# Two transformer layers: latent and windowed attention, squared-ReLU MLPs

A Trainium2 kernel in Tile, and a series of changes to it. Each change is traced through the code, then its result is given.

The kernel runs two layers over 512 tokens of width 1024: latent attention (pool `mla`) with an MLP (`mlp0`), then windowed attention with sinks (`swa`) with an MLP (`mlp1`). Most fp32 operands of matmuls are split into a high and a low F32R tile, and `three` pairs them for three matmuls on TensorE into PSUM, which has six `mm` and two `tr` banks. Each MLP is cut into four blocks, and each block replaces its up product, and each but the last its down product, by seven products of quarter sums, taken in the order that `FIRST_STEPS`, `STEPS` and `LAST_STEPS` give. Weights come as one stream: `prep` and `prepare` split entries ahead, most of them into four `wh` and four `wl` slots, up to `state["hold"]`, and `weights` hands them out in order. Data dependencies and slot releases order the rest, while `pe` keeps matmuls and most sync DMAs in program order.

## The inputs

The reference program's inputs, by name, type and shape:

~~~text
x: float32 [1, 512, 1024]
mla_w_in: float32 [1, 1024, 704]
mla_g_q: float32 [1, 384]
mla_g_kv: float32 [1, 256]
mla_w_uq: float32 [1, 384, 8, 192]
mla_w_uk: float32 [1, 256, 8, 128]
mla_w_uv: float32 [1, 256, 8, 128]
mla_w_o: float32 [1, 1024, 1024]
kv_w_shared: float32 [1024, 512]
swa_w_q: float32 [1, 1024, 1024]
swa_sinks: float32 [1, 16]
swa_w_o: float32 [1, 1024, 1024]
rel_bias: float32 [32, 16]
mlp_w_up: float32 [2, 1024, 4096]
mlp_w_down: float32 [2, 4096, 1024]
ln_mix_g: float32 [2, 1024]
ln_mix_b: float32 [2, 1024]
ln_mlp_g: float32 [2, 1024]
ln_mlp_b: float32 [2, 1024]
~~~

## The kernel

This version passes the check below. Parts that the changes do not touch are left out, as marked.

~~~python
import math
from contextlib import ExitStack
import numpy as np
import concourse.bass as bass
from concourse import mybir
F32 = mybir.dt.float32
F32R = mybir.dt.float32r
AF = mybir.ActivationFunctionType
ALU = mybir.AluOpType
PSUM = bass.MemoryType.PSUM
DRAM = bass.MemoryType.DRAM
P = 128
D = 1024
S = 512
NT = S // P
KD = D // P
QR, KVR = 384, 256
H = 8
NOPE, ROPE = 128, 64
FF = 4096
NFF = 4
SQH, SKVH, SHD = 16, 4, 64
GRP = SQH // SKVH
ALPHA = math.sqrt(2.0)
MLA_SCALE = (NOPE + ROPE) ** -0.5
SWA_SCALE = SHD ** -0.5
NEG = -3.0e38
LN_EPS, RMS_EPS = 1e-5, 1e-6
BANDW = 384
POOL_O, POOL_SO = (0, 2), (0, 1, 2)
WARM = 10
ON_POOL = ("w_h", "w_o", "w_sq", "w_so")
STEPS = "U'1 D5 U'2 D3 U'5 D6 D7 U'3 D4 U'6 U'7 U'4 D'1 D'2"
FIRST_STEPS, LAST_STEPS = "U'1 U'2 U'5 U'3 U'6 U'7 U'4 D'1 D'2", "U'1 D5 U'2 D3 U'5 D6 D7 U'3 U'6 U'7 U'4 D4"
AHEAD_S, AHEAD_B = 3, 2
C_MASK, C_COS, C_SIN = 0, 512, 768
C_ALL = 1024
def build(tc, nc, io, out):
    with ExitStack() as top:
        cp = top.enter_context(tc.tile_pool(name="cp", bufs=1))
        wp = top.enter_context(tc.tile_pool(name="wp", bufs=1))
        xp = top.enter_context(tc.tile_pool(name="xp", bufs=1))
        sp = top.enter_context(tc.tile_pool(name="sp", bufs=1))
        ps = top.enter_context(tc.tile_pool(name="ps", bufs=1, space=PSUM))
        dr = top.enter_context(tc.tile_pool(name="dr", bufs=1, space=DRAM))
        n_names = [0]
        lo, hi = slice(0, 64), slice(64, 128)
        def nm(s):
            n_names[0] += 1
            return f"{s}_{n_names[0]}"
        def bank(cols=512, tag="mm", bufs=6):
            return ps.tile([P, cols], F32, tag=tag, bufs=bufs, name=nm(tag), padded_shape=[P, 512])
        def tbank():
            return bank(512, "tr", 2)
        def f32(ap):
            return ap.bitcast(F32)
        def split(dst_h, dst_l, src, engine=None, keep=False):
            high = nc.scalar.activation(dst_h, src, AF.Copy)
            if keep:
                pe(high)
            low = (engine or nc.vector).tensor_sub(dst_l, src, f32(dst_h))
            if pinned[0] and engine in (None, nc.vector):
                pe(low)
            return high, low
        def behind(pair):
            both = ExitStack()
            for ins in pair or ():
                both.enter_context(tc.issue_after(ins.ins))
            return both
        def pe(ins):
            tc.keep_in_program_order(ins)
        pinned = [False]
        def pin(ins):
            if pinned[0]:
                pe(ins)
        def group(dst, pairs, first=True, last=True, **kw):
            for i, (st, mv) in enumerate(pairs):
                pe(nc.tensor.matmul(
                    dst, st, mv, start=first and i == 0, stop=last and i == len(pairs) - 1, **kw
                ))
        def three(sh, sl, mh, ml):
            return [(sh, mh), (sh, ml), (sl, mh)]
        stream, off_ring = [], []
        fetchers, at_hand, fetched = {}, {}, set()
        def tiles_of_weights(aside=None):
            if aside:
                return aside()
            wh = wp.tile([P, 1024], F32R, tag="wh", bufs=4, name=nm("wh"))
            wl = wp.tile([P, 1024], F32R, tag="wl", bufs=4, name=nm("wl"))
            return wh, wl
        def raw_tile():
            return wp.tile([P, 1024], F32, tag="raw", bufs=2, name=nm("raw"))
# ... lines 93 to 106 left out
            def fetch(raw):
                at_hand[index] = raw
                fetched.add(index)
                pe(nc.sync.dma_start(raw[:, : ap.shape[-1]], ap))
# ... lines 111 to 113 left out
        def aside_of(i):
            mp = mlp_pool[0]
            if i == 3:
                return [mp.tile([P, 1024], F32R, tag=tag, bufs=1, name=nm("w_" + tag)) for tag in ("a11", "a21")]
            tag, bufs = (("fac", 3), ("quada", 1), ("quadb", 1))[i]
            pair = mp.tile([P, 2, 1024], F32R, tag=tag, bufs=bufs, name=nm("w_" + tag))
            return pair[:, 0], pair[:, 1]
        mlp_pool = [None]
        def queue_seven(name, key, chunk):
            quads = {}
            def half(a, jp):
                if a not in quads:
                    if (key, a) == ("U", "a"):
                        quads[a] = xp.tile([P, 4, 512], F32, tag="xt", bufs=8, name=nm("wq"))
                    elif (key, a) == ("U", "b"):
                        quads[a] = xtok.tile([P, 4, 512], F32, tag="gb", bufs=1, name=nm("wq"))
                    else:
                        quads[a] = mlp_pool[0].tile([P, 4, 512], F32, tag="quad" + a, bufs=1, name=nm("wq"))
                return quads[a][:, 2 * jp : 2 * jp + 2, :]
            def flat(ap):
                return ap.rearrange("p a b -> p (a b)")
# ... lines 135 to 141 left out
            def loaded(a, jp, at, *more, aside=None):
                pe(nc.sync.dma_start(half(a, jp), chunk(*at, jp)))
                return grown(a, jp, *more, aside=aside)
# ... lines 145 to 159 left out
            def add(n, asides=(None, None)):
                for jp, aside in enumerate(asides):
                    make = (lambda jp=jp, aside=aside: of[n](jp, aside)) if aside else (lambda jp=jp: of[n](jp))
                    stream.append((name, make))
                    off_ring.append(aside is not None)
            return add
        def steps_of():
            rows = [(-1, FIRST_STEPS)] + [(q, STEPS) for q in range(NFF - 2)] + [(NFF - 2, LAST_STEPS)]
            for q, row in rows:
                for x in row.split():
                    yield x[0], q + ("'" in x), int(x[-1])
# ... lines 171 to 185 left out
        def mlp_stream(l):
            holds.append(len(stream) + 1)
            def up(q):
                return lambda r, c, jp: io["up"][
                    l, q * 8 + 4 * c + 2 * jp : q * 8 + 4 * c + 2 * jp + 2, :, r * 512 : (r + 1) * 512
                ].rearrange("c p x -> p c x")
            def down(q):
                return lambda r, c, jp: io["down"][l, q * 8 + 4 * c + 2 * (1 - r) + jp].rearrange(
                    "p (a b) -> p a b", a=2
                )
# ... lines 196 to 218 left out
        AHEAD = 4
        def prep(i, *pieces):
            name, make = stream[i]
            ready[i] = (name, *make(*pieces))
        def prepare(n):
            state["hold"] += n
            while state["next"] < state["hold"]:
                prep(state["next"])
                state["next"] += 1
        def weights(name):
            i = state["at"]
            state["at"] += 1
            while state["next"] < len(stream):
                on_ring = len([j for j in range(i, state["next"] + 1) if not off_ring[j]])
                if on_ring > AHEAD or state["next"] >= state["hold"] or (off_ring[state["next"]] and mlp_pool[0] is None):
                    break
                prep(state["next"])
                state["next"] += 1
            got, wh, wl = ready.pop(i)
            assert got == name
            return wh, wl
        def xt_pair():
            hs = [xp.tile([P, 4, S], F32R, tag="xt", bufs=8, name=nm("xth")) for _ in range(2)]
            ls = [xp.tile([P, 4, S], F32R, tag="xt", bufs=8, name=nm("xtl")) for _ in range(2)]
            return hs, ls
        class Feat:
            def __init__(self):
                self.hs, self.ls = xt_pair()
            def h(self, k, cols=slice(0, S)):
                return self.hs[k // 4][:, k % 4, cols]
            def l(self, k, cols=slice(0, S)):
                return self.ls[k // 4][:, k % 4, cols]
            def turn(self, t):
                turn_tokens(t, self)
        zeros = cp.tile([P, P + 512], F32R, name="zeros")
# ... lines 254 to 257 left out
        xraw = [xp.tile([P, 4, S], F32, tag="xt", bufs=8, name=nm("xraw")) for _ in range(2)]
        def load_x(k, n):
            at = k // 4, slice(k % 4, k % 4 + n)
            src = xraw[at[0]][:, at[1], :]
            pe(nc.sync.dma_start(src, io["xT"][:, k : k + n, :]))
            split(x0.hs[at[0]][:, at[1], :], x0.ls[at[0]][:, at[1], :], src)
        state["hold"] = len(stream)
        prep(0, 2, lambda j: load_x(j, 1))
        spare = [xp.tile([P, 2, 1024], F32, tag="xt", bufs=8, name=nm("spare")) for _ in range(2)]
        for kp in range(1, 4):
            load_x(2 * kp, 2)
            if kp > 1:
                fetchers[kp](spare[0][:, kp - 2, :])
            prep(kp)
        for i in range(4, 8):
            fetchers[i](spare[1][:, i - 4, :] if i < 6 else raw_tile())
        state["next"] = 4
        ident = cp.tile([P, P], F32, name="ident")
        pe(nc.sync.dma_start(ident, io["ident"]))
        gq = cp.tile([P, 3], F32, name="gq")
        pe(nc.sync.dma_start(gq, io["g_q"]))
        gkv = cp.tile([P, 2], F32, name="gkv")
        pe(nc.sync.dma_start(gkv, io["g_kv"]))
        sink = cp.tile([P, SQH], F32, name="sink")
        pe(nc.sync.dma_start(sink, io["sinks"].partition_broadcast(P)))
        relb = cp.tile([33, SQH], F32, name="relb")
# ... lines 284 to 286 left out
        half = cp.tile([P, 1], F32, name="half")
        nc.gpsimd.memset(half, -0.5)
        sink8 = cp.tile([P, SQH], F32, name="sink8")
        nc.vector.tensor_scalar(sink8, sink, 8.0, None, ALU.mult)
        def rsqrt_of(v):
            r = sp.tile([P, 1], F32, tag="rs", bufs=8, name=nm("rs"))
            nc.gpsimd.tensor_tensor(r, v, half, ALU.pow)
            return r
        xs = [None] * NT
        def load_gb(g, b):
            gb = xtok.tile([P, 2, D], F32, tag="gb", bufs=1, name=nm("gb"))
            pe(nc.sync.dma_start(gb[:, 0, :], g.partition_broadcast(P)))
            pe(nc.sync.dma_start(gb[:, 1, :], b.partition_broadcast(P)))
            return gb
        def layer_norm(t, gb, dst):
            x = xs[t]
            mv = sp.tile([P, 2], F32, tag="mv", bufs=4, name=nm("mv"))
            pin(nc.vector.bn_aggr(mv, stats[t]))
            stats[t] = None
            v = sp.tile([P, 1], F32, tag="v", bufs=8, name=nm("v"))
            pin(nc.vector.tensor_scalar(v, mv[:, 1:2], LN_EPS, None, ALU.add))
            r = rsqrt_of(v)
            pin(nc.vector.scalar_tensor_tensor(x, x, mv[:, 0:1], gb[:, 0, :], ALU.subtract, ALU.mult))
            n = 2 if dst is None and t == NT - 1 else 1
            for i in range(n):
                c = slice(i * D // n, (i + 1) * D // n)
                pin(nc.vector.scalar_tensor_tensor(x[:, c], x[:, c], r, gb[:, 1, c], ALU.mult, ALU.add))
                if dst is None:
                    nc.sync.dma_start(out[t * P : (t + 1) * P, c], x[:, c])
        def turn_tokens(t, dst):
            tk = slice(t * P, (t + 1) * P)
            for n in range(2):
                pt = tbank().rearrange("p (a b) -> p a b", a=4)
                for a in range(4):
                    k = n * 4 + a
                    pe(nc.tensor.transpose(pt[:, a, :], xs[t][:, k * P : (k + 1) * P], ident))
                split(dst.hs[n][:, :, tk], dst.ls[n][:, :, tk], pt)
        class Pair:
            def __init__(self, hs, ls):
                self.hs, self.ls = hs, ls
            def h(self, k, cols):
                return self.hs[k // 4][:, k % 4, cols]
            def l(self, k, cols):
                return self.ls[k // 4][:, k % 4, cols]
        class TokMajor:
            def __init__(self, src, evac, name):
                self.src, self.evac, self.name = src, evac, name
                self.w, self.b, self.done = [], {}, set()
            def group(self, b, t, kp, w, cols=slice(0, 512)):
                tk = slice(t * P, (t + 1) * P)
                wh, wl = w
                for kk in range(2):
                    k, c = 2 * kp + kk, slice(kk * 512 + cols.start, kk * 512 + cols.stop)
                    group(b, three(self.src.h(k, tk), self.src.l(k, tk), wh[:, c], wl[:, c]), k == 0, k == 7)
            def part(self, t, kp):
                while len(self.w) <= kp:
                    self.w.append(weights(self.name))
                if t not in self.b:
                    self.b[t] = bank()
                self.group(self.b[t], t, kp, self.w[kp])
                self.done.add((t, kp))
                if kp == 3:
                    self.evac(t, slice(0, 512), self.b[t])
            def finish(self, gb=None, dst=None, early=None):
                for kp in range(4):
                    for t in range(NT):
                        if (t, kp) not in self.done:
                            self.part(t, kp)
                if gb is not None:
                    gb = gb()
                    ws = [weights(self.name) for _ in range(4)]
                    for t in range(NT):
                        n = 2 if dst is None and t == NT - 1 else 1
                        for i in range(n):
                            c = slice(i * 512 // n, (i + 1) * 512 // n)
                            b = bank(512 // n)
                            for kp in range(4):
                                self.group(b, t, kp, ws[kp], c)
                            pinned[0] = early
                            with tc.high_priority():
                                self.evac(t, slice(512 + c.start, 512 + c.stop), b)
                            pinned[0] = False
                        pinned[0] = early
                        with tc.high_priority():
                            layer_norm(t, gb, dst)
                        if early:
                            prepare(early[t])
                        pinned[0] = False
                        if dst is not None and t in (1, 2):
                            with tc.high_priority():
                                dst.turn(t - 1)
                else:
                    bs = [bank() for _ in range(NT)]
                    for kp in range(4):
                        w = weights(self.name)
                        for t in range(NT):
                            self.group(bs[t], t, kp, w)
                    for t in range(NT):
                        self.evac(t, slice(512, D), bs[t])
        def run_steps(units, ahead, scores, turn, mix, fill, per, lag, rest):
            total = sum(f[0] for f in fill)
            n, spent, at = len(units), 0.0, 0
            for u in range(-ahead, n):
                if u + ahead < n:
                    scores(*units[u + ahead])
                target = total * (u + ahead + 1) / (n + ahead)
                while at < len(fill) and (spent < target or fill[at][1] <= u) and fill[at][2] <= u:
                    fill[at][3]()
                    spent += fill[at][0]
                    at += 1
                if u < 0:
                    continue
                turn(*units[u])
                if u >= lag and (u - lag) % per == per - 1:
                    mix(units[u - lag][0])
            for f in fill[at:]:
                f[3]()
            for f in rest:
                f()
            for u in range(n, n + lag):
                if (u - lag) % per == per - 1:
                    mix(units[u - lag][0])
        stats = [None] * NT
        def count(t, c):
            n = 256 if t == NT - 1 else 512
            if stats[t] is None:
                stats[t] = sp.tile([P, D // n, 6], F32, tag="bn", bufs=4, name=nm("bn"), padded_shape=[P, 4, 6])
            for i in range(c.start // n, c.stop // n):
                pin(nc.vector.bn_stats(stats[t][:, i, :], xs[t][:, i * n : (i + 1) * n]))
        def add_scaled(t, c, b):
            pin(nc.vector.scalar_tensor_tensor(xs[t][:, c], xs[t][:, c], ALPHA, b, ALU.mult, ALU.add))
        def add_plain(t, c, b):
            nc.vector.tensor_add(xs[t][:, c], b, xs[t][:, c])
        def add_scaled_last(t, c, b):
            add_scaled(t, c, b)
            count(t, c)
        def add_last(t, c, b):
            add_plain(t, c, b)
            count(t, c)
        def feat_major(src, w, dst, cols=slice(0, S), ks=range(KD)):
            wh, wl = w
            for k in ks:
                kc = slice(k * P, (k + 1) * P)
                group(dst, three(wh[:, kc], wl[:, kc], src.h(k, cols), src.l(k, cols)), k == 0, k == KD - 1)
        def begin(src, chunks):
            state["hold"] = len(stream)
            ws = [weights(name) for name, _ in chunks]
            for half_ in range(2):
                cols = slice(half_ * 256, half_ * 256 + 256)
                for i, (_, evac) in enumerate(chunks):
                    b = bank(256)
                    early = half_ == 0 and i == len(chunks) - 1
                    feat_major(src, ws[i], b, cols, range(4))
                    if early:
                        with tc.high_priority():
                            src.turn(NT - 1)
                    feat_major(src, ws[i], b, cols, range(4, KD))
                    evac(cols, b)
                    if half_ == 0 and i == 1:
                        with tc.high_priority():
                            src.turn(NT - 2)
        class Factors:
            def __init__(self, mp):
                self.mp = mp
            def scratch(self):
                return self.mp.tile([P, 4, 256], F32, tag="uv", bufs=3, name=nm("uv"))
            def sum(self, n, a11, a12, a21, a22):
                if n == 5:
                    self.a = self.scratch()
                    nc.vector.tensor_sub(self.a, a21, a22)
                    return self.a
                if n == 3:
                    nc.vector.tensor_sub(self.a, self.a, a11)
                    self.b = self.scratch()
                    nc.vector.tensor_add(self.b, a12, self.a)
                    return self.b
                if n == 7:
                    nc.vector.tensor_sub(self.b, a11, a21)
                    return self.b
                return {1: a11, 2: a12, 4: a22, 6: self.a if n == 6 else None}[n]
        class XFactors(Factors):
            def __init__(self, mp):
                super().__init__(mp)
                self.tiles = {}
                self.xf = [None] * 2
            def part(self, n, p):
                at = {1: (0, 0), 2: (0, 1), 5: (1, 0), 3: (1, 1), 6: (2, 0), 7: (2, 1), 4: (3, p)}[n]
                tile = (at[0], p if n != 4 else 0)
                if tile not in self.tiles:
                    self.tiles[tile] = xp.tile([P, 2, 4, 256], F32R, tag="xt", bufs=8, name=nm(("xth", "xtl")[p]))
                return self.tiles[tile][:, at[1]]
            def turn(self, t):
                half_, tk = t // 2, slice(t % 2 * P, (t % 2 + 1) * P)
                if t % 2 == 0:
                    self.xf[half_] = self.mp.tile([P, 2, 4, 256], F32R, tag="fac", bufs=3, name=nm("xf"))
                pts = []
                for n in range(2):
                    pt = tbank().rearrange("p (a b) -> p a b", a=4)
                    pts.append(pt)
                    for a in range(4):
                        k = n * 4 + a
                        pe(nc.tensor.transpose(pt[:, a, :], xs[t][:, k * P : (k + 1) * P], ident))
                    if half_ == 0:
                        split(self.part(n + 1, 0)[:, :, tk], self.part(n + 1, 1)[:, :, tk], pt)
                    nc.scalar.activation(f32(self.xf[half_][:, n, :, tk]), pt, AF.Copy)
                if half_ == 1:
                    if t % 2 == 0:
                        self.a = self.scratch()
                    nc.vector.tensor_sub(self.a[:, :, tk], pts[0], f32(self.xf[1][:, 1, :, tk]))
                    split(self.part(5, 0)[:, :, tk], self.part(5, 1)[:, :, tk], self.a[:, :, tk], keep=True)
                if t == NT - 1:
                    state["hold"] = len(stream)
                    quarters = [f32(self.xf[i][:, n]) for i in range(2) for n in range(2)]
                    first = split(self.part(3, 0), self.part(3, 1), self.sum(3, *quarters))
                    with behind(first):
                        for n in (6, 7, 4):
                            split(self.part(n, 0), self.part(n, 1), self.sum(n, *quarters))
                    state["first"] = first
        def mlp(src, gb, dst, mp):
            u2 = [mp.tile([P, 512], F32, name=nm("u2")) for _ in range(2)]
            lows, highs = slice(0, 512), slice(512, D)
            own_bank = {1: 1, 2: 1, 5: 5, 7: 7, 4: 7, 6: 6}
            def take(t, c, b):
                nc.vector.tensor_sub(xs[t][:, c], xs[t][:, c], b)
            class Block:
                def __init__(self, q):
                    self.q = q
                    self.g = {}
                    self.banks = {}
                    self.down = Factors(mp)
                    self.fac = {}
                def bank(self, key, i):
                    if (key, i) not in self.banks:
                        self.banks[key, i] = tbank() if key == ("U", 6) else bank()
                    return self.banks[key, i]
                def quarter(self, name):
                    if name not in self.g:
                        self.g[name] = mp.tile([P, 4, 256], F32, tag=name, bufs=1, name=nm(name))
                    return self.g[name]
# ... lines 526 to 543 left out
                def up_out(self, n, i):
                    pairs = slice(2 * i, 2 * i + 2)
                    of = lambda key: self.banks[("U", key), i].rearrange("p (a b) -> p a b", a=2)
                    done = None
                    if n == 1:
                        if i == 0:
                            self.u = self.down.scratch()
                        nc.scalar.activation(self.u[:, pairs], of(1), AF.Copy)
                    elif n == 2:
                        nc.scalar.activation(self.quarter("a12")[:, pairs], of(1), AF.Relu)
                        if i == 1:
                            nc.scalar.activation(self.g["a12"], self.g["a12"], AF.Square)
                    elif n == 6:
                        if i == 0:
                            self.v = self.down.scratch()
                        nc.vector.tensor_add(self.u[:, pairs], of(6), self.u[:, pairs])
                        nc.vector.tensor_sub(self.v[:, pairs], of(5), self.u[:, pairs])
# ... lines 561 to 565 left out
                    elif n == 4:
                        done = "a22"
                        nc.vector.tensor_add(self.quarter(done)[:, pairs], of(7), self.u[:, pairs])
                    if done and i == 1:
                        nc.scalar.activation(self.g[done], self.g[done], AF.Relu)
                        nc.scalar.activation(self.g[done], self.g[done], AF.Square)
                def factor(self, n, quad=False):
                    if quad:
                        f = mp.tile([P, 2, 4, 256], F32R, tag="quada", bufs=1, name=nm("fac"))
                    else:
                        f = mp.tile([P, 2, 4, 256], F32R, tag="fac", bufs=3, name=nm("fac"))
                    g = [self.g.get(a) for a in ("a11", "a12", "a21", "a22")]
                    split(f[:, 0], f[:, 1], g[2] if n == 0 else self.down.sum(n, *g))
                    self.fac[n] = f
                def down_(self, n):
                    w = [weights("down") for _ in range(2)]
                    f = self.fac.pop(n)
                    key = {3: 5}.get(n) or own_bank[n]
                    for t in range(2):
                        tk = slice(t * P, (t + 1) * P)
                        b = self.bank(("D", key), t)
                        for m in range(4):
                            wh, wl = w[m // 2]
                            c = slice(m % 2 * 512, (m % 2 + 1) * 512)
                            group(
                                b, three(f[:, 0, m, tk], f[:, 1, m, tk], wh[:, c], wl[:, c]),
                                n not in (2, 3, 4) and m == 0, m == 3, skip_group_check=True,
                            )
                        add = add_scaled if self.q == 0 else add_plain
                        if n == 1 and self.q == 0:
                            nc.vector.tensor_copy(u2[t], b)
                        elif n in (1, 6):
                            nc.vector.tensor_add(u2[t], b, u2[t])
                        elif n == 2:
                            add(t, lows, b)
                        elif n == 5:
                            add(2 + t, highs, b)
                        elif n == 3:
# ... lines 604 to 606 left out
                        elif n == 4:
                            add(2 + t, lows, b)
            blocks = [Block(q) for q in range(NFF)]
            steps = list(steps_of())
# ... lines 611 to 616 left out
            for i, (which, q, n) in enumerate(steps):
                if which == "U":
                    blocks[q].up(n)
                else:
                    blocks[q].down_(n)
                    if (q, n) == (NFF - 2, 6):
                        for t in range(2):
                            take(t, highs, u2[t])
                            take(2 + t, highs, u2[t])
                            add_plain(2 + t, lows, u2[t])
                for q_, n_ in sorted(at.get(i, ()), key=lambda x: [y[2] for y in steps if y[0] == "D" and y[1] == x[0]].index(x[1])):
                    blocks[q_].factor(n_)
            b = blocks[NFF - 1]
            b.factor(2)
            b.factor(1)
            b.factor(4)
            b.factor(0, True)
            class Hidden:
                def h(self, k, cols):
                    return self.of(0, k, cols)
                def l(self, k, cols):
                    return self.of(1, k, cols)
                def of(self, p, k, cols):
                    n = ((2, 1), (4, 0))[cols.start // 256][k // 4]
                    return b.fac[n][:, p, k % 4, cols.start % 256 : cols.start % 256 + P]
            if dst is not None:
                state["hold"] = first_sq
            TokMajor(Hidden(), add_last, "down").finish(gb, dst, dst and (0, 0, 0, 1))
        ed = dr.tile([SQH, BANDW], F32, name="ed")
        band = dr.tile([SQH, P, 256], F32, name="band")
        with tc.tile_pool(name="mla", bufs=1) as mp:
            const = mp.tile([P, C_ALL], F32, name="const")
            with tc.issue_after(small.ins):
                nc.sync.dma_start(const, io["const"])
            cmask = const[:, C_MASK : C_MASK + 512]
            cos = const[:, C_COS : C_COS + 256].rearrange("p (t d) -> p t d", t=NT)
            sin = const[:, C_SIN : C_SIN + 256].rearrange("p (t d) -> p t d", t=NT)
            ckv_h = mp.tile([P, 2, S], F32R, name="ckv_h")
            ckv_l = mp.tile([P, 2, S], F32R, name="ckv_l")
            khh = mp.tile([P, S], F32R, name="khh")
            kll = mp.tile([P, S], F32R, name="kll")
            cq_h = mp.tile([P, 3, S], F32R, name="cq_h")
            cq_l = mp.tile([P, 3, S], F32R, name="cq_l")
            qrot = mp.tile([P, NT, 512], F32, name="qrot")
            def scratch():
                return mp.tile([P, 512], F32, tag="p", bufs=4, name=nm("p"))
            def normed(b, n):
                junk = scratch()
                ss = sp.tile([P, 1], F32, tag="ss", bufs=4, name=nm("ss"))
                nc.scalar.activation(junk[:, :n], b[:, :n], AF.Square, accum_out=ss)
                v = sp.tile([P, 1], F32, tag="v", bufs=8, name=nm("v"))
                nc.vector.tensor_scalar(v, ss, 1.0 / n, RMS_EPS, ALU.mult, ALU.add)
                r = rsqrt_of(v)
                c = scratch()
                nc.vector.tensor_scalar(c[:, :n], b[:, :n], r, None, ALU.mult)
                return c
            def normed_t(nrm, fs, g, dst_h, dst_l):
                for f in fs:
# ... lines 675 to 680 left out
                    )
            def rope(dst, src, t, n, other):
                s = src.rearrange("p (h d) -> p h d", h=n)
                d = dst.rearrange("p (h d) -> p h d", h=n)
                w = other.rearrange("p (h d) -> p h d", h=n)
                cb = cos[:, t : t + 1, :].broadcast_to([P, n, 64])
                nc.vector.tensor_mul(d, s, cb)
                for a, b in ((0, 32), (32, 0)):
                    sb = sin[:, t : t + 1, a : a + 32].broadcast_to([P, n, 32])
                    nc.vector.tensor_mul(w[:, :, a : a + 32], s[:, :, b : b + 32], sb)
                nc.vector.tensor_add(dst, dst, other)
            kr2 = [mp.tile([P, NT, P], F32, tag=("kh", "kl")[a], bufs=2, name=nm("kr2")) for a in range(2)]
            def rot_key(t, b):
                kr = sp.tile([P, 2, 64], F32, tag="kr", bufs=2, name=nm("kr"))
# ... lines 695 to 756 left out
            def values_in():
                v_h.append(xp.tile([P, NT, S], F32R, tag="xt", bufs=8, name=nm("vh")))
                v_l.append(xp.tile([P, NT, S], F32R, tag="xt", bufs=8, name=nm("vl")))
# ... lines 760 to 768 left out
            def head_keys(h):
                heads[h]["w"] = wh, wl = weights("w_h")
                kh = mp.tile([P, S], F32R, tag="kh", bufs=2, name=nm("kh"))
                kl = mp.tile([P, S], F32R, tag="kl", bufs=2, name=nm("kl"))
# ... lines 773 to 778 left out
            def head_queries(h):
                wh, wl = heads[h]["w"]
                qh = mp.tile([P, S], F32R, tag="qh", bufs=2, name=nm("qh"))
                ql = mp.tile([P, S], F32R, tag="ql", bufs=2, name=nm("ql"))
                b = bank()
                for r in range(3):
                    cc = slice(256 + r * P, 256 + (r + 1) * P)
                    group(b, three(wh[:, cc], wl[:, cc], cq_h[:, r, :], cq_l[:, r, :]), r == 0, r == 2)
                split(qh, ql, b)
                heads[h]["q"] = qh, ql
            def pair_rotary(hp):
# ... lines 790 to 792 left out
                for j, (own, other) in enumerate(((lo, hi), (hi, lo))):
                    qr = mp.tile([P, S], F32R, tag="qr", bufs=3, name=nm("qr"))
# ... lines 795 to 815 left out
            oh = [xp.tile([P, 4, S], F32R, tag="xt", bufs=8, name=nm("oh")) for _ in range(2)]
            ol = [xp.tile([P, 4, S], F32R, tag="xt", bufs=8, name=nm("ol")) for _ in range(2)]
            def scores(h, i):
# ... lines 819 to 829 left out
                if i == 0:
                    for name in ("mx", "nb", "sm", "ri"):
                        a[name] = sp.tile([P, NT], F32, tag=name, bufs=3, name=nm(name))
# ... lines 833 to 846 left out
            def turn(h, i):
                a = heads[h]
                if i == 0:
                    a["pt"] = [
                        mp.tile([P, NT, S], F32R, tag=f"pt{part}", bufs=2, name=nm("pt")) for part in range(2)
                    ]
                p = a["p", i]
                pt = tbank()
                for kb in range(i + 1):
                    pe(nc.tensor.transpose(pt[:, kb * P : (kb + 1) * P], p[:, kb * P : (kb + 1) * P], ident))
                c = slice(i * P, (i + 1) * P)
                pth, ptl = a["pt"]
                split(
                    pth[:, : i + 1, c], ptl[:, : i + 1, c], pt[:, : (i + 1) * P].rearrange("p (a b) -> p a b", b=P)
                )
            def mix(h):
# ... lines 863 to 872 left out
                split(oh[h // 4][:, h % 4, :], ol[h // 4][:, h % 4, :], b)
            proj = TokMajor(Pair(oh, ol), add_scaled_last, "w_o")
            w1 = []
            def values_first():
                w1.append(weights("w_uv"))
                values_in()
            fill = []
            for h in range(2, H):
                if h == 4:
                    fill.append((0, 99, -9, values_first))
                    for t in range(NT):
                        fill.append((1.3, 17, -9, lambda t=t: values(w1[0], t)))
                fill.append((1.3, 4 * h - AHEAD_S - 1, -9, lambda h=h: head_keys(h)))
                if h % 2 == 0:
                    fill.append((0.9, 4 * h - AHEAD_S - 1, -9, lambda h=h: pair_rotary(h // 2)))
                fill.append((2.0, 4 * h - AHEAD_S - 1, -9, lambda h=h: head_queries(h)))
            for t in range(2):
                for kp in range(3):
                    fill.append((1.3, 99, max(8 * kp + 10, 29 * t), lambda t=t, kp=kp: proj.part(t, kp)))
            pair_rotary(0)
            head_keys(1)
            head_queries(1)
            run_steps([(h, i) for h in range(H) for i in range(NT)], AHEAD_S, scores, turn, mix, fill, NT, 2,
                      [lambda kp=kp: proj.part(2, kp) for kp in range(2)])
        xtok = top.enter_context(tc.tile_pool(name="xtok", bufs=1))
        for t in range(NT):
            xs[t] = xtok.tile([P, D], F32, tag="x", bufs=NT, name=nm("x"))
            pe(nc.sync.dma_start(xs[t], io["x"][t * P : (t + 1) * P, :]))
        gb = lambda: load_gb(io["ln_mix_g"][0], io["ln_mix_b"][0])
        x2 = Feat()
        with tc.tile_pool(name="mlp0", bufs=1) as mp:
            mlp_pool[0] = mp
            state["hold"] = holds[0]
            x1 = XFactors(mp)
            proj.finish(gb, x1, (0, 2, 1, 2))
            mlp(x1, lambda: load_gb(io["ln_mlp_g"][0], io["ln_mlp_b"][0]), x2, mp)
        mlp_pool[0] = None
        with tc.tile_pool(name="swa", bufs=1) as mp:
            khh = [mp.tile([P, S], F32R, name=nm("skh")) for _ in range(SKVH)]
            kll = [mp.tile([P, S], F32R, name=nm("skl")) for _ in range(SKVH)]
            def keys(m, cols, b):
                for a, (own, other) in enumerate(((lo, hi), (hi, lo))):
                    j = 2 * m + a
                    for to in (own, other):
                        nc.scalar.activation(khh[j][to, cols], b[own, :], AF.Copy)
                        nc.vector.tensor_sub(kll[j][to, cols], b[own, :], f32(khh[j][own, cols]))
            vv = mp.tile([P, NT, SKVH, P], F32R, name="vv")
# ... lines 920 to 930 left out
            oh = [xp.tile([P, 4, S], F32R, tag="xt", bufs=8, name=nm("oh")) for _ in range(2)]
            ol = [xp.tile([P, 4, S], F32R, tag="xt", bufs=8, name=nm("ol")) for _ in range(2)]
            bias = [None] * 8
            def load_bias(m):
                bias[m] = mp.tile([P, 2, 256], F32, tag="bias", bufs=2, name=nm("bias"))
                nc.sync.dma_start(bias[m], band[2 * m : 2 * m + 2].rearrange("h i j -> i h j"))
            qs = [None] * SQH
            qb = [None] * 8
            def queries(m, part):
                if part == 0:
                    qb[m] = (weights("w_sq"), bank())
                w, b = qb[m]
                feat_major(x2, w, b, ks=range(4 * part, 4 * part + 4))
# ... lines 944 to 946 left out
            def query_parts(m, cols, b):
                if qs[2 * m] is None:
                    qs[2 * m : 2 * m + 2] = [mp.tile([P, S], F32R, tag="q", bufs=4, name=nm("q")) for _ in range(2)]
# ... lines 950 to 955 left out
            def scores(h, _):
                j = h // GRP
                q = qs[h]
                nb = sp.tile([P, NT], F32, tag="nb", bufs=3, name=nm("nb"))
                sm = sp.tile([P, NT], F32, tag="sm", bufs=3, name=nm("sm"))
                ri = sp.tile([P, NT], F32, tag="ri", bufs=3, name=nm("ri"))
# ... lines 962 to 982 left out
                p = mp.tile([P, NT, 256], F32, tag="p", bufs=3, name=nm("p"))
# ... lines 984 to 996 left out
            def turn(h, _):
                p = ps_of[h]
                pth = mp.tile([P, NT, 256], F32R, tag="pth", bufs=2, name=nm("pth"))
                ptl = mp.tile([P, NT, 256], F32R, tag="ptl", bufs=2, name=nm("ptl"))
                for k2 in range(2):
                    pt = tbank().rearrange("p (a b) -> p a b", a=2)
                    for a in range(2):
                        kb = 2 * k2 + a
                        pe(nc.tensor.transpose(pt[:, a, 0:P], p[:, kb, P:256], ident))
                        if kb + 1 < NT:
                            pe(nc.tensor.transpose(pt[:, a, P:256], p[:, kb + 1, 0:P], ident))
                    if k2 == 0:
                        split(pth[:, 0:2, :], ptl[:, 0:2, :], pt)
                    else:
                        flat = lambda z: z.rearrange("p a b -> p (a b)")
                        c = slice(512, 512 + 384)
                        split(flat(pth)[:, c], flat(ptl)[:, c], flat(pt)[:, 0:384])
                pts[h] = pth, ptl
            ob = [None] * 8
            def mix(h):
                m, a, j = h // 2, h % 2, h // GRP
                if a == 0:
                    ob[m] = mp.tile([P, S], F32, tag="o", bufs=2, name=nm("o"))
# ... lines 1020 to 1022 left out
                for kb in range(NT):
                    w = 256 if kb + 1 < NT else P
                    group(
                        b[:, kb * P : kb * P + w],
                        [(vv[:, kb, j, :], pth[:, kb, :w]), (vv[:, kb, j, :], ptl[:, kb, :w])],
                        kb == 0, kb == NT - 1, skip_group_check=True,
                    )
                low = mp.tile([64, S], F32, tag="low", bufs=2, name=nm("low"))
                nc.scalar.activation(low, b[hi, :], AF.Copy)
                nc.vector.tensor_add(o[(lo, hi)[a], :], b[lo, :], low)
                if a == 1:
                    split(oh[m // 4][:, m % 4, :], ol[m // 4][:, m % 4, :], o, nc.gpsimd)
            proj = TokMajor(Pair(oh, ol), add_scaled_last, "w_so")
            fill = []
            for m in range(1, 8):
                for part in range(2):
                    fill.append((2.6, 2 * m - AHEAD_B - 3 + part, -9, lambda m=m, part=part: queries(m, part)))
                if m == 1:
                    for t in range(1, NT):
                        fill.append((2.6, 0, -9, lambda t=t: values(t)))
            for t in range(2):
                for kp in range(3):
                    fill.append((1.3, 99, (11, 14)[t] + kp, lambda t=t, kp=kp: proj.part(t, kp)))
            load_bias(0)
            begin(
                x2,
                [("w_k", lambda cols, b, m=m: keys(m, cols, b)) for m in range(2)]
                + [("w_sq", lambda cols, b: query_parts(0, cols, b))],
            )
            values(0)
            run_steps([(h, 0) for h in range(SQH)], AHEAD_B, scores, turn, mix, fill, 1, 1,
                      [lambda kp=kp: proj.part(2, kp) for kp in range(2)])
        gb = lambda: load_gb(io["ln_mix_g"][1], io["ln_mix_b"][1])
        with tc.tile_pool(name="mlp1", bufs=1) as mp:
            mlp_pool[0] = mp
            state["hold"] = holds[1]
            x3 = XFactors(mp)
            proj.finish(gb, x3, (0, 2, 1, 2))
            mlp(x3, lambda: load_gb(io["ln_mlp_g"][1], io["ln_mlp_b"][1]), None, mp)
def _const_block():
    c = np.zeros((P, C_ALL), np.float32)
# ... lines 1064 to 1081 left out
    for col in range(BANDW):
        if valid[col]:
            oh[bucket[col], col] = 8.0
        else:
            oh[32, col] = NEG
    return c, oh
def _feat_chunks(w):
    k, m = w.shape
    return w.reshape(k // P, P, m // P, P).transpose(2, 1, 0, 3).reshape(m // P, P, -1)
def _tok_chunks(w):
    k, n = w.shape
    a = w.reshape(k // 256, 2, P, n // 512, 512).transpose(3, 0, 2, 1, 4)
    return a.reshape(n // 512 * (k // 256), P, 1024)
def _pairs(w):
    k, n = w.shape
    return w.reshape(k // 256, 2, P, n).transpose(0, 2, 1, 3).reshape(k // 256, P, 2 * n)
def kernel(**inputs):
# ... lines 1099 to 1147 left out
    for name, v in host.items():
        v = np.ascontiguousarray(v)
        arrays[f"in_{name}"] = v
        io[name] = nc.dram_tensor(f"in_{name}", v.shape, F32, kind="ExternalInput").ap()
    out = nc.dram_tensor("out_0", (S, D), F32, kind="ExternalOutput").ap()
# ... lines 1153 to 1157 left out
~~~

## The check

Each version is built for the chip and then run in the instruction-level simulator with its race detector on. The run must end, and the outputs must be finite and agree with the reference within bounds. A version can fail by a data race (a PSUM bank conflict among them), a semaphore race, a deadlock, NaN or inf, wrong values, a read of memory that it has not written, or a refusal by the build. The simulator fills memory that was never written with NaN and refuses most reads of bytes that still belong to an earlier tile. Tile gives a tile its slot at its first write; tiles of one tag take their slots in the order in which the code first writes them, while other ready work may be reordered; a deadlock over slots is found when the kernel is built.

## Change 1, to the kernel above

~~~diff
--- before.py
+++ after.py
@@ -31,7 +31,7 @@
 WARM = 10
 ON_POOL = ("w_h", "w_o", "w_sq", "w_so")
 STEPS = "U'1 D5 U'2 D3 U'5 D6 D7 U'3 D4 U'6 U'7 U'4 D'1 D'2"
-FIRST_STEPS, LAST_STEPS = "U'1 U'2 U'5 U'3 U'6 U'7 U'4 D'1 D'2", "U'1 D5 U'2 D3 U'5 D6 D7 U'3 U'6 U'7 U'4 D4"
+FIRST_STEPS, LAST_STEPS = "U'1 U'2 U'5 U'3 U'6 U'7 D'2 U'4 D'1", "U'1 D5 U'2 D3 U'5 D6 D7 U'3 U'6 U'7 U'4 D4"
 AHEAD_S, AHEAD_B = 3, 2
 C_MASK, C_COS, C_SIN = 0, 512, 768
 C_ALL = 1024
@@ -581,6 +581,8 @@
                     w = [weights("down") for _ in range(2)]
                     f = self.fac.pop(n)
                     key = {3: 5}.get(n) or own_bank[n]
+                    if self.q == 0 and n == 2:
+                        key = 2
                     for t in range(2):
                         tk = slice(t * P, (t + 1) * P)
                         b = self.bank(("D", key), t)
@@ -589,11 +591,12 @@
                             c = slice(m % 2 * 512, (m % 2 + 1) * 512)
                             group(
                                 b, three(f[:, 0, m, tk], f[:, 1, m, tk], wh[:, c], wl[:, c]),
-                                n not in (2, 3, 4) and m == 0, m == 3, skip_group_check=True,
+                                (n not in (2, 3, 4) or key == 2) and m == 0, m == 3, skip_group_check=True,
                             )
                         add = add_scaled if self.q == 0 else add_plain
                         if n == 1 and self.q == 0:
                             nc.vector.tensor_copy(u2[t], b)
+                            add_plain(t, lows, b)
                         elif n in (1, 6):
                             nc.vector.tensor_add(u2[t], b, u2[t])
                         elif n == 2:
~~~

The change moves `D'2` ahead of `U'4` and `D'1` in `FIRST_STEPS`, gives it its own bank key in block 0 with a start of its own, and adds `D'1` to `lows` separately. Two things are to be checked: whether `xs[t]` in `lows` receives the scaled residual and each product exactly once, and whether the `mm` banks and `fac` slots come free in the new order.

In block 0 `D'2` now has `key = 2`, so `self.bank(("D", key), t)` makes a fresh bank, and `(n not in (2, 3, 4) or key == 2) and m == 0` starts it. Its 12 matmuls leave product 2 alone there, and `add` is `add_scaled`: `lows` becomes ALPHA times the residual plus product 2. `D'1` follows, starts bank `("D", 1)`, is copied to `u2[t]`, and `add_plain(t, lows, b)` adds product 1 unscaled. Both write `xs[t]`, so code order holds: one scaling, each product once. Later blocks keep key 1, where `n == 2` accumulates onto product 1.

By `D'2`, keys 1, 5, 3 and 7 of the up side have taken two `mm` tiles each, eight in six slots; `U'6` uses `tbank()`. Only `U'4` remains, and it reads `of(7)`. The pairs of keys 1, 5 and 3 are done, which beside key 7's pair leaves four slots for `D'2` and `D'1`.

`factor(2)` reads only `a12`, finished at `U'2`, and only `D'2` reads its `fac` tile. That slot is released earlier than before, and nothing `D'2` waits for stands behind it.

Verdict: it passes the check.

Result: the version passed the check.

## Change 2, to the kernel above

~~~diff
--- before.py
+++ after.py
@@ -907,7 +907,7 @@
             proj.finish(gb, x1, (0, 2, 1, 2))
             mlp(x1, lambda: load_gb(io["ln_mlp_g"][0], io["ln_mlp_b"][0]), x2, mp)
         mlp_pool[0] = None
-        with tc.tile_pool(name="swa", bufs=1) as mp:
+        with tc.tile_pool(name="swa", bufs=1, reuse_waits="tile") as mp:
             khh = [mp.tile([P, S], F32R, name=nm("skh")) for _ in range(SKVH)]
             kll = [mp.tile([P, S], F32R, name=nm("skl")) for _ in range(SKVH)]
             def keys(m, cols, b):
@@ -1053,7 +1053,7 @@
             run_steps([(h, 0) for h in range(SQH)], AHEAD_B, scores, turn, mix, fill, 1, 1,
                       [lambda kp=kp: proj.part(2, kp) for kp in range(2)])
         gb = lambda: load_gb(io["ln_mix_g"][1], io["ln_mix_b"][1])
-        with tc.tile_pool(name="mlp1", bufs=1) as mp:
+        with tc.tile_pool(name="mlp1", bufs=1, reuse_waits="tile") as mp:
             mlp_pool[0] = mp
             state["hold"] = holds[1]
             x3 = XFactors(mp)
~~~

The change opens the pools `swa` and `mlp1` with `reuse_waits="tile"`, leaving their tiles and code as they were. Two things are to be checked: whether every tile of `swa` and `mlp1` waits for the last access to all earlier tiles whose bytes it takes, and whether those waits form no cycle with the instructions kept in program order by `pe`.

`swa` opens after `mlp0` has closed. What runs next reads elsewhere: `begin` reads `x2`, a `Feat` in `xp`; `x2.turn` reads `xs` in `xtok` and `ident` in `cp`; weights are `wh` and `wl` in `wp`. `mlp1` opens after `swa`, and its `proj.finish` reads `Pair(oh, ol)`, which are `xt` tiles of `xp`. So the last access to every `mlp0` or `swa` tile is written before the next pool opens. A tile's release depends on all its accessors, so a wait per tile covers each of them.

A circle needs an access to an old tile that depends on a write in the new pool. The last accesses in `mlp0` are the matmuls on `b.fac`, evacuated by `add_last` into `xs`. In `swa` the last `mix` needs an `mm` bank while `proj` holds those of t = 0, 1 and 2. Six minus three leaves three, and `add_scaled_last`, which frees the held ones, writes only `xs` and `stats`. `pe` puts later code behind earlier code, and every one of these waits points back too.

Verdict: it passes the check.

Result: the version passed the check.

## Change 3, on top of change 1

~~~diff
--- before.py
+++ after.py
@@ -298,7 +298,7 @@
             pe(nc.sync.dma_start(gb[:, 0, :], g.partition_broadcast(P)))
             pe(nc.sync.dma_start(gb[:, 1, :], b.partition_broadcast(P)))
             return gb
-        def layer_norm(t, gb, dst):
+        def layer_norm(t, gb, dst, within=None):
             x = xs[t]
             mv = sp.tile([P, 2], F32, tag="mv", bufs=4, name=nm("mv"))
             pin(nc.vector.bn_aggr(mv, stats[t]))
@@ -306,6 +306,8 @@
             v = sp.tile([P, 1], F32, tag="v", bufs=8, name=nm("v"))
             pin(nc.vector.tensor_scalar(v, mv[:, 1:2], LN_EPS, None, ALU.add))
             r = rsqrt_of(v)
+            if within:
+                within()
             pin(nc.vector.scalar_tensor_tensor(x, x, mv[:, 0:1], gb[:, 0, :], ALU.subtract, ALU.mult))
             n = 2 if dst is None and t == NT - 1 else 1
             for i in range(n):
@@ -347,7 +349,7 @@
                 self.done.add((t, kp))
                 if kp == 3:
                     self.evac(t, slice(0, 512), self.b[t])
-            def finish(self, gb=None, dst=None, early=None):
+            def finish(self, gb=None, dst=None, early=None, within=None):
                 for kp in range(4):
                     for t in range(NT):
                         if (t, kp) not in self.done:
@@ -368,7 +370,7 @@
                             pinned[0] = False
                         pinned[0] = early
                         with tc.high_priority():
-                            layer_norm(t, gb, dst)
+                            layer_norm(t, gb, dst, within if t == NT - 1 else None)
                         if early:
                             prepare(early[t])
                         pinned[0] = False
@@ -429,7 +431,6 @@
                 kc = slice(k * P, (k + 1) * P)
                 group(dst, three(wh[:, kc], wl[:, kc], src.h(k, cols), src.l(k, cols)), k == 0, k == KD - 1)
         def begin(src, chunks):
-            state["hold"] = len(stream)
             ws = [weights(name) for name, _ in chunks]
             for half_ in range(2):
                 cols = slice(half_ * 256, half_ * 256 + 256)
@@ -445,6 +446,9 @@
                     if half_ == 0 and i == 1:
                         with tc.high_priority():
                             src.turn(NT - 2)
+                if half_ == 0:
+                    prepare(1)
+            state["hold"] = len(stream)
         class Factors:
             def __init__(self, mp):
                 self.mp = mp
@@ -642,25 +646,29 @@
                 def of(self, p, k, cols):
                     n = ((2, 1), (4, 0))[cols.start // 256][k // 4]
                     return b.fac[n][:, p, k % 4, cols.start % 256 : cols.start % 256 + P]
+            within = None
             if dst is not None:
                 state["hold"] = first_sq
-            TokMajor(Hidden(), add_last, "down").finish(gb, dst, dst and (0, 0, 0, 1))
+                early = mp.tile([P, 4, 256], F32, tag="a12", bufs=1, name=nm("w_sq"))
+                fetchers[first_sq](early.rearrange("p a b -> p (a b)"))
+                within = lambda: prepare(1)
+            TokMajor(Hidden(), add_last, "down").finish(gb, dst, dst and (0, 0, 0, 0), within)
         ed = dr.tile([SQH, BANDW], F32, name="ed")
         band = dr.tile([SQH, P, 256], F32, name="band")
         with tc.tile_pool(name="mla", bufs=1) as mp:
+            qrot = mp.tile([P, NT, 512], F32, name="qrot")
+            cq_h = mp.tile([P, 3, S], F32R, name="cq_h")
+            cq_l = mp.tile([P, 3, S], F32R, name="cq_l")
+            ckv_h = mp.tile([P, 2, S], F32R, name="ckv_h")
+            ckv_l = mp.tile([P, 2, S], F32R, name="ckv_l")
             const = mp.tile([P, C_ALL], F32, name="const")
             with tc.issue_after(small.ins):
                 nc.sync.dma_start(const, io["const"])
             cmask = const[:, C_MASK : C_MASK + 512]
             cos = const[:, C_COS : C_COS + 256].rearrange("p (t d) -> p t d", t=NT)
             sin = const[:, C_SIN : C_SIN + 256].rearrange("p (t d) -> p t d", t=NT)
-            ckv_h = mp.tile([P, 2, S], F32R, name="ckv_h")
-            ckv_l = mp.tile([P, 2, S], F32R, name="ckv_l")
             khh = mp.tile([P, S], F32R, name="khh")
             kll = mp.tile([P, S], F32R, name="kll")
-            cq_h = mp.tile([P, 3, S], F32R, name="cq_h")
-            cq_l = mp.tile([P, 3, S], F32R, name="cq_l")
-            qrot = mp.tile([P, NT, 512], F32, name="qrot")
             def scratch():
                 return mp.tile([P, 512], F32, tag="p", bufs=4, name=nm("p"))
             def normed(b, n):
@@ -897,7 +905,7 @@
             head_queries(1)
             run_steps([(h, i) for h in range(H) for i in range(NT)], AHEAD_S, scores, turn, mix, fill, NT, 2,
                       [lambda kp=kp: proj.part(2, kp) for kp in range(2)])
-        xtok = top.enter_context(tc.tile_pool(name="xtok", bufs=1))
+        xtok = top.enter_context(tc.tile_pool(name="xtok", bufs=1, reuse_waits="tile"))
         for t in range(NT):
             xs[t] = xtok.tile([P, D], F32, tag="x", bufs=NT, name=nm("x"))
             pe(nc.sync.dma_start(xs[t], io["x"][t * P : (t + 1) * P, :]))
~~~

The change fetches the first `w_sq` weights into an `a12` tile, prepares them inside the last `layer_norm`, moves `begin`'s hold, reorders `mla`'s tiles and gives `xtok` `reuse_waits="tile"`. Two things are to be checked: whether each `weights` call in `begin` finds its entry prepared with `wh`/`wl` slots free, and whether `early` and `xs` are written only after the last access to the bytes they take.

`prepare` runs `while state["next"] < state["hold"]`, and the hold is `first_sq`. `prepare(0)`, then `within` with `prepare(1)` in the last `layer_norm`, leave every entry up to `first_sq` in `ready`. The three `weights` calls of `begin` take two `w_k` and the first `w_sq`, so `ready.pop(i)` finds each. The four `wh` slots belonged to `ws`, whose last readers, the groups of t = 3, stand before `within`. Three entries take three slots, and `prepare(1)` after the first half takes the fourth, while the second half still reads the other three.

`early` has tag `a12`, one slot. The last block's `a12` is read by `b.factor(2)`, written above `early`, so the DMA waits for that split. `within` reads `early` inside `mlp0`.

The `xs` loads stand after `mla` has closed, and `proj` reads `oh` and `ol` of `xp`, so every access to `qrot`, `cq_h` and the others comes first. The last `mix` needs an `mm` bank; `proj` holds three of six, so that `mix` does not wait for an evacuation into `xs`.

Verdict: it passes the check.

Result: the version passed the check.

## Change 4, on top of change 3

~~~diff
--- before.py
+++ after.py
@@ -431,6 +431,7 @@
                 kc = slice(k * P, (k + 1) * P)
                 group(dst, three(wh[:, kc], wl[:, kc], src.h(k, cols), src.l(k, cols)), k == 0, k == KD - 1)
         def begin(src, chunks):
+            state["hold"] = len(stream)
             ws = [weights(name) for name, _ in chunks]
             for half_ in range(2):
                 cols = slice(half_ * 256, half_ * 256 + 256)
@@ -446,9 +447,6 @@
                     if half_ == 0 and i == 1:
                         with tc.high_priority():
                             src.turn(NT - 2)
-                if half_ == 0:
-                    prepare(1)
-            state["hold"] = len(stream)
         class Factors:
             def __init__(self, mp):
                 self.mp = mp
@@ -911,14 +909,14 @@
             pe(nc.sync.dma_start(xs[t], io["x"][t * P : (t + 1) * P, :]))
         gb = lambda: load_gb(io["ln_mix_g"][0], io["ln_mix_b"][0])
         x2 = Feat()
-        with tc.tile_pool(name="mlp0", bufs=1) as mp:
+        with tc.tile_pool(name="mlp0", bufs=1, reuse_waits="tile") as mp:
             mlp_pool[0] = mp
             state["hold"] = holds[0]
             x1 = XFactors(mp)
             proj.finish(gb, x1, (0, 2, 1, 2))
             mlp(x1, lambda: load_gb(io["ln_mlp_g"][0], io["ln_mlp_b"][0]), x2, mp)
         mlp_pool[0] = None
-        with tc.tile_pool(name="swa", bufs=1) as mp:
+        with tc.tile_pool(name="swa", bufs=1, reuse_waits="tile") as mp:
             khh = [mp.tile([P, S], F32R, name=nm("skh")) for _ in range(SKVH)]
             kll = [mp.tile([P, S], F32R, name=nm("skl")) for _ in range(SKVH)]
             def keys(m, cols, b):
@@ -1064,7 +1062,7 @@
             run_steps([(h, 0) for h in range(SQH)], AHEAD_B, scores, turn, mix, fill, 1, 1,
                       [lambda kp=kp: proj.part(2, kp) for kp in range(2)])
         gb = lambda: load_gb(io["ln_mix_g"][1], io["ln_mix_b"][1])
-        with tc.tile_pool(name="mlp1", bufs=1) as mp:
+        with tc.tile_pool(name="mlp1", bufs=1, reuse_waits="tile") as mp:
             mlp_pool[0] = mp
             state["hold"] = holds[1]
             x3 = XFactors(mp)
~~~

The change puts `begin`'s hold back at its start, drops its `prepare(1)`, and opens `mlp0`, `swa` and `mlp1` with `reuse_waits="tile"`. Two things are to be checked: whether each tile of the three pools waits for every earlier tile under its bytes without a cycle, and whether the weights prepared ahead by `begin` get `wh`/`wl` slots in the order in which they are written.

Tiles of `mla` and `swa` are touched only inside their `with`: each `proj.finish` behind them reads `Pair(oh, ol)` in `xp` and `wh`/`wl` in `wp`. `mlp0` ends with `TokMajor(Hidden(), add_last, "down")`, which reads `b.fac`; `early` is read there too, through `within`. `begin` then reads `x2` in `xp` and `xs` in `xtok`. All accesses to an old tile are thus written before the next pool opens, and a release depends on all accessors. The last `mix` of either attention finds three `mm` banks beside the three that `proj` holds, so no old access waits for the new pool.

When `begin` starts, `state["next"]` is `first_sq + 1`. With AHEAD = 4 its three `weights` calls let at most one more entry each be prepared: `wh` tiles four, five and six. The fourth takes the slot that `ws` left. The fifth and sixth wait for the two `w_k` tiles, last read by `feat_major` in the second half. Those matmuls read only `w_k` and `x2`, and these splits are not pinned, since `pinned[0]` is False. Slots pass on in written order.

Verdict: it passes the check.

Result: the version passed the check.

## Change 5, on top of change 3

~~~diff
--- before.py
+++ after.py
@@ -667,8 +667,13 @@
             cmask = const[:, C_MASK : C_MASK + 512]
             cos = const[:, C_COS : C_COS + 256].rearrange("p (t d) -> p t d", t=NT)
             sin = const[:, C_SIN : C_SIN + 256].rearrange("p (t d) -> p t d", t=NT)
+            ckv_h = mp.tile([P, 2, S], F32R, name="ckv_h")
+            ckv_l = mp.tile([P, 2, S], F32R, name="ckv_l")
             khh = mp.tile([P, S], F32R, name="khh")
             kll = mp.tile([P, S], F32R, name="kll")
+            cq_h = mp.tile([P, 3, S], F32R, name="cq_h")
+            cq_l = mp.tile([P, 3, S], F32R, name="cq_l")
+            qrot = mp.tile([P, NT, 512], F32, name="qrot")
             def scratch():
                 return mp.tile([P, 512], F32, tag="p", bufs=4, name=nm("p"))
             def normed(b, n):
@@ -905,20 +910,20 @@
             head_queries(1)
             run_steps([(h, i) for h in range(H) for i in range(NT)], AHEAD_S, scores, turn, mix, fill, NT, 2,
                       [lambda kp=kp: proj.part(2, kp) for kp in range(2)])
-        xtok = top.enter_context(tc.tile_pool(name="xtok", bufs=1, reuse_waits="tile"))
+        xtok = top.enter_context(tc.tile_pool(name="xtok", bufs=1))
         for t in range(NT):
             xs[t] = xtok.tile([P, D], F32, tag="x", bufs=NT, name=nm("x"))
             pe(nc.sync.dma_start(xs[t], io["x"][t * P : (t + 1) * P, :]))
         gb = lambda: load_gb(io["ln_mix_g"][0], io["ln_mix_b"][0])
         x2 = Feat()
-        with tc.tile_pool(name="mlp0", bufs=1) as mp:
+        with tc.tile_pool(name="mlp0", bufs=1, reuse_waits="tile") as mp:
             mlp_pool[0] = mp
             state["hold"] = holds[0]
             x1 = XFactors(mp)
             proj.finish(gb, x1, (0, 2, 1, 2))
             mlp(x1, lambda: load_gb(io["ln_mlp_g"][0], io["ln_mlp_b"][0]), x2, mp)
         mlp_pool[0] = None
-        with tc.tile_pool(name="swa", bufs=1) as mp:
+        with tc.tile_pool(name="swa", bufs=1, reuse_waits="tile") as mp:
             khh = [mp.tile([P, S], F32R, name=nm("skh")) for _ in range(SKVH)]
             kll = [mp.tile([P, S], F32R, name=nm("skl")) for _ in range(SKVH)]
             def keys(m, cols, b):
@@ -1064,7 +1069,7 @@
             run_steps([(h, 0) for h in range(SQH)], AHEAD_B, scores, turn, mix, fill, 1, 1,
                       [lambda kp=kp: proj.part(2, kp) for kp in range(2)])
         gb = lambda: load_gb(io["ln_mix_g"][1], io["ln_mix_b"][1])
-        with tc.tile_pool(name="mlp1", bufs=1) as mp:
+        with tc.tile_pool(name="mlp1", bufs=1, reuse_waits="tile") as mp:
             mlp_pool[0] = mp
             state["hold"] = holds[1]
             x3 = XFactors(mp)
~~~

The change declares `ckv_h`, `ckv_l`, `cq_h`, `cq_l` and `qrot` again after `const`, keeping the earlier declarations, and moves `reuse_waits="tile"` from `xtok` to `mlp0`, `swa` and `mlp1`. Two things are to be checked: whether the repeated declarations are accepted and leave `mla` room and slots for the written tiles, and whether tiles of the three pools wait for every earlier tile under their bytes without a cycle.

Each repeated line carries the same `name` and the same variable, for instance `qrot = mp.tile([P, NT, 512], F32, name="qrot")`. Two tiles of one default tag share its slot, as a tile declared again in a loop does, so `mla` needs no further bytes. Between the two declarations stand only `const`, its DMA, the slices `cmask`, `cos` and `sin`, and the declarations of `khh`, `kll` and the five tiles themselves. No line writes or reads the first five tiles, and after the rebinding no function reaches them. A slot is given at the first write, so the first five hold none and the second five get theirs.

`mlp0` comes after `mla`, whose tiles nothing touches once it closes: `proj.finish` reads `oh` and `ol` in `xp`. `mlp0` ends with reads of `b.fac` and, through `within`, of `early`. `swa` reads `x2` and `xs` from `xp` and `xtok`, and `mlp1` gets `oh` and `ol` from `xp`. All waits thus point to earlier code, and a release covers all accessors. Each last `mix` has three `mm` banks beside the three held by `proj`, so no access waits on a later pool.

Verdict: it passes the check.

Result: the version passed the check.

## Change 6, to the kernel above

~~~diff
--- before.py
+++ after.py
@@ -31,7 +31,7 @@
 WARM = 10
 ON_POOL = ("w_h", "w_o", "w_sq", "w_so")
 STEPS = "U'1 D5 U'2 D3 U'5 D6 D7 U'3 D4 U'6 U'7 U'4 D'1 D'2"
-FIRST_STEPS, LAST_STEPS = "U'1 U'2 U'5 U'3 U'6 U'7 U'4 D'1 D'2", "U'1 D5 U'2 D3 U'5 D6 D7 U'3 U'6 U'7 U'4 D4"
+FIRST_STEPS, LAST_STEPS = "U'1 U'2 U'5 U'3 U'6 U'7 D'2 U'4 D'1", "U'1 D5 U'2 D3 U'5 D6 D7 U'3 U'6 U'7 U'4 D4"
 AHEAD_S, AHEAD_B = 3, 2
 C_MASK, C_COS, C_SIN = 0, 512, 768
 C_ALL = 1024
~~~

The change moves `D'2` ahead of `U'4` and `D'1` in `FIRST_STEPS`, leaving `down_` as it is. Two things are to be checked: whether the first matmul of block 0 into the bank `("D", 1)` starts its accumulation, and whether `add(t, lows, b)` and the copy into `u2[t]` each read the products meant for them.

With the new `FIRST_STEPS`, block 0 reaches `down_(2)` before `down_(1)`. There `key = {3: 5}.get(n) or own_bank[n]` is 1, and `(("D", 1), t)` is not yet in `self.banks`, so `bank()` makes a new `mm` tile. The start argument is `n not in (2, 3, 4) and m == 0`, which is False for n = 2. All 12 matmuls for each t go in with start False, and no other matmul has written the tile. The up side has taken eight `mm` tiles, keys 1, 5, 3 and 7 twice each, so this ninth lies on an earlier tile's bank. By the Trainium skill's page "PSUM — Partial Sum Buffer", a matmul without `first_mm` adds where the bit is set, and earlier matmuls set it. The accumulation takes in bytes that still belong to the earlier tile, on a chip as well.

`add(t, lows, b)` is meant to read products 1 and 2, and finds product 2 on old content. `D'1` then starts the bank again, so `u2[t]` is right but `lows` never gets product 1. That second fault shows only in the compared output; the read of the foreign bytes comes first and stops the run.

Verdict: it reads memory that it has not written, or goes out of bounds.

Result: the version read memory that it had not written, or went out of bounds.

~~~text
RuntimeError: Attempt to read data for psum tensor mm_496_2546 (id: 148) accessed memory that's potentially conflicting with
  - mm_465_2288 (line 52, 
~~~

## Change 7, on top of change 3

~~~diff
--- before.py
+++ after.py
@@ -656,19 +656,19 @@
         ed = dr.tile([SQH, BANDW], F32, name="ed")
         band = dr.tile([SQH, P, 256], F32, name="band")
         with tc.tile_pool(name="mla", bufs=1) as mp:
-            qrot = mp.tile([P, NT, 512], F32, name="qrot")
-            cq_h = mp.tile([P, 3, S], F32R, name="cq_h")
-            cq_l = mp.tile([P, 3, S], F32R, name="cq_l")
-            ckv_h = mp.tile([P, 2, S], F32R, name="ckv_h")
-            ckv_l = mp.tile([P, 2, S], F32R, name="ckv_l")
             const = mp.tile([P, C_ALL], F32, name="const")
             with tc.issue_after(small.ins):
                 nc.sync.dma_start(const, io["const"])
             cmask = const[:, C_MASK : C_MASK + 512]
             cos = const[:, C_COS : C_COS + 256].rearrange("p (t d) -> p t d", t=NT)
             sin = const[:, C_SIN : C_SIN + 256].rearrange("p (t d) -> p t d", t=NT)
+            ckv_h = mp.tile([P, 2, S], F32R, name="ckv_h")
+            ckv_l = mp.tile([P, 2, S], F32R, name="ckv_l")
             khh = mp.tile([P, S], F32R, name="khh")
             kll = mp.tile([P, S], F32R, name="kll")
+            cq_h = mp.tile([P, 3, S], F32R, name="cq_h")
+            cq_l = mp.tile([P, 3, S], F32R, name="cq_l")
+            qrot = mp.tile([P, NT, 512], F32, name="qrot")
             def scratch():
                 return mp.tile([P, 512], F32, tag="p", bufs=4, name=nm("p"))
             def normed(b, n):
@@ -911,14 +911,14 @@
             pe(nc.sync.dma_start(xs[t], io["x"][t * P : (t + 1) * P, :]))
         gb = lambda: load_gb(io["ln_mix_g"][0], io["ln_mix_b"][0])
         x2 = Feat()
-        with tc.tile_pool(name="mlp0", bufs=1) as mp:
+        with tc.tile_pool(name="mlp0", bufs=1, reuse_waits="tile") as mp:
             mlp_pool[0] = mp
             state["hold"] = holds[0]
             x1 = XFactors(mp)
             proj.finish(gb, x1, (0, 2, 1, 2))
             mlp(x1, lambda: load_gb(io["ln_mlp_g"][0], io["ln_mlp_b"][0]), x2, mp)
         mlp_pool[0] = None
-        with tc.tile_pool(name="swa", bufs=1) as mp:
+        with tc.tile_pool(name="swa", bufs=1, reuse_waits="tile") as mp:
             khh = [mp.tile([P, S], F32R, name=nm("skh")) for _ in range(SKVH)]
             kll = [mp.tile([P, S], F32R, name=nm("skl")) for _ in range(SKVH)]
             def keys(m, cols, b):
@@ -1064,7 +1064,7 @@
             run_steps([(h, 0) for h in range(SQH)], AHEAD_B, scores, turn, mix, fill, 1, 1,
                       [lambda kp=kp: proj.part(2, kp) for kp in range(2)])
         gb = lambda: load_gb(io["ln_mix_g"][1], io["ln_mix_b"][1])
-        with tc.tile_pool(name="mlp1", bufs=1) as mp:
+        with tc.tile_pool(name="mlp1", bufs=1, reuse_waits="tile") as mp:
             mlp_pool[0] = mp
             state["hold"] = holds[1]
             x3 = XFactors(mp)
~~~

The change returns `qrot`, `cq_h`, `cq_l`, `ckv_h` and `ckv_l` to their places after `const` in `mla`, and opens `mlp0`, `swa` and `mlp1` with `reuse_waits="tile"`. Two things are to be checked: whether the `xs` loads wait for every `mla` tile now under `xtok` without a cycle, and whether each tile of the three pools waits for every earlier tile under its bytes.

`const`, `ckv_h`, `khh`, `cq_h`, `qrot` and the other `mla` tiles have all their accesses inside that `with`; the `xs` loads stand below it. Before these loads, `proj.part` has run for t = 0, 1 and 2 and holds three `mm` banks until `self.evac` at `kp == 3`, which needs `xs`. The last `mix` needs a bank too, and six minus three leaves three, so `mix` does not wait for the loads. Which `mla` tile lies under `xtok` does not matter, since none is accessed later: `proj` reads `oh` and `ol` in `xp`.

A release depends on all accessors of a tile. For `mlp0` these are `mla` accesses, all earlier. For `swa` they are `mlp0` accesses, ending with the matmuls on `b.fac` and the split of `early` through `within`, both inside the pool; `begin` reads `x2` and `xs` of `xp` and `xtok`. For `mlp1` they are `swa` accesses, ending with the last `mix`; `proj.finish` reads `xp` and `wp`. Each wait points to earlier code, as `pe` does, so all can be met.

Verdict: it passes the check.

Result: the version passed the check.
